# A change to a kernel

A Trainium2 kernel in Tile. Each change is traced through the code before it is run; then its result is given, and at the end why.

## The inputs

From the reference program:

~~~python
D_MODEL = 1024
BATCH = 1
SEQ = 1024
DEPTH = 1
DEC_BATCH = 1
DEC_SEQ = 512
PAST_LEN = 128
HEAD_DIM = 128
N_Q_HEADS = 8
N_KV_HEADS = 2
GROUP = N_Q_HEADS // N_KV_HEADS
Q_WIDTH = N_Q_HEADS * HEAD_DIM
KV_WIDTH = N_KV_HEADS * HEAD_DIM
WINDOW = 128
BLOCK = 128
ROT_DIM = HEAD_DIM // 4
ROPE_THETA = 500000.0
NEG_BIG = -1e30
LRU_WIDTH = 1280
LRU_BLOCKS = 10
LRU_BLOCK_DIM = LRU_WIDTH // LRU_BLOCKS
CONV_WIDTH = 4
CONV_PAD_LEFT = 2
LRU_C = 8.0
N_DIRS = 2
D_FF = ((8 * D_MODEL // 3 + 255) // 256) * 256
EPS = 1e-6
IN_WIDTH = Q_WIDTH + 2 * KV_WIDTH + 2 * LRU_WIDTH + 2 * D_MODEL
kernel_name = "hybrid_swa_rglru_parallel_encoder"
_drawn_inputs = setup_inputs
def setup_inputs(seed: int = 0) -> dict:
    key = jax.random.key(seed)
    ks = jax.random.split(key, 24)
    f32 = jnp.float32
    def nrm(k, shape, fan_in):
        return jax.random.normal(k, shape, f32) * (fan_in ** -0.5)
    def gain(k):
        return 1.0 + 0.05 * jax.random.normal(k, (DEPTH, D_MODEL), f32)
    a0 = jax.random.uniform(ks[12], (DEPTH, N_DIRS, LRU_WIDTH), f32, 0.9, 0.999)
    sig = a0 ** (1.0 / LRU_C)
    lam = jnp.log(sig) - jnp.log1p(-sig)
    return {
        "x_prompt": jax.random.normal(ks[0], (BATCH, SEQ, D_MODEL), f32),
        "x_sample": jax.random.normal(ks[1], (DEC_BATCH, DEC_SEQ, D_MODEL), f32),
        "norm_mix_pre": gain(ks[2]),
        "w_in": nrm(ks[3], (DEPTH, D_MODEL, IN_WIDTH), D_MODEL),
        "attn_sink": 0.5 * jax.random.normal(ks[4], (DEPTH, N_Q_HEADS), f32),
        "conv_w": nrm(ks[5], (DEPTH, CONV_WIDTH, LRU_WIDTH), CONV_WIDTH),
        "conv_b": 0.02 * jax.random.normal(ks[6], (DEPTH, LRU_WIDTH), f32),
        "lru_w_a": nrm(ks[7], (DEPTH, N_DIRS, LRU_BLOCKS, LRU_BLOCK_DIM, LRU_BLOCK_DIM), LRU_BLOCK_DIM),
        "lru_b_a": 0.02 * jax.random.normal(ks[8], (DEPTH, N_DIRS, LRU_WIDTH), f32),
        "lru_w_i": nrm(ks[9], (DEPTH, N_DIRS, LRU_BLOCKS, LRU_BLOCK_DIM, LRU_BLOCK_DIM), LRU_BLOCK_DIM),
        "lru_b_i": 0.02 * jax.random.normal(ks[10], (DEPTH, N_DIRS, LRU_WIDTH), f32),
        "lru_lambda": lam,
        "w_attn_proj": nrm(ks[13], (DEPTH, Q_WIDTH, D_MODEL), Q_WIDTH),
        "w_rec_proj": nrm(ks[14], (DEPTH, LRU_WIDTH, D_MODEL), LRU_WIDTH),
        "w_out": nrm(ks[15], (DEPTH, D_MODEL, D_MODEL), D_MODEL),
        "norm_mix_post": gain(ks[16]),
        "norm_ffn_pre": gain(ks[17]),
        "w_ffn_in": nrm(ks[18], (DEPTH, D_MODEL, 2 * D_FF), D_MODEL),
        "w_ffn_out": nrm(ks[19], (DEPTH, D_FF, D_MODEL), D_FF),
        "norm_ffn_post": gain(ks[20]),
    }
def setup_inputs(seed=0):
    import zlib
    import numpy as np
    out = dict(_drawn_inputs(seed))
    spreads = {}
    factors = {'attn_sink': 8.0, 'lru_b_a': 8.0, 'lru_b_i': 8.0}
    for name, (base, spread) in spreads.items():
        noise = np.random.default_rng([zlib.crc32(name.encode()), seed]).standard_normal(out[name].shape)
        drawn = base * np.exp(spread * noise) if base else spread * noise
        out[name] = __import__('jax').numpy.asarray(drawn.astype(out[name].dtype))
    for name, factor in factors.items():
        out[name] = (out[name] * factor).astype(out[name].dtype)
    return out
~~~

## The kernel

This version passes the check below.

~~~python
from contextlib import ExitStack
import numpy as np
import concourse.bass as bass
import concourse.tile as tile
from concourse import mybir
from concourse._compat import with_exitstack
F32 = mybir.dt.float32
F32R = mybir.dt.float32r
I32 = mybir.dt.int32
AF = mybir.ActivationFunctionType
ALU = mybir.AluOpType
PSUM = bass.MemoryType.PSUM
DRAM = bass.MemoryType.DRAM
D = 1024
KD = 8
T = 1536
CH = 512
SEQS = ((0, 1024), (1024, 512))
NB = 12
HD = 128
NQ = 8
NKV = 2
GRP = 4
NL = 10
FF = 2816
KF = 22
EPS = 1e-6
SCALE = 1.0 / float(np.sqrt(128.0))
NEG = -1e30
BLK_SEQ = [(0, 8)] * 8 + [(8, 12)] * 4
O_CONVW, O_CONVB, O_BA, O_BI, O_LAM = 0, 40, 50, 70, 90
O_NPRE, O_NPOST, O_NFFN, O_NFPOST, O_SINK = 110, 118, 126, 134, 142
NPAR = 150
LN2_HI = 0.693145751953125
LN2_LO = 1.42860682030941723212e-06
LOG2E = 1.4426950408889634
@with_exitstack
def layer(ctx, tc, xT, par, w_z, w_v, w_g, w_pa, w_pr, w_o, w_fi, w_fo, rope, cst, yT):
    nc = tc.nc
    pe, act, dve, pool, sp = nc.tensor, nc.scalar, nc.vector, nc.gpsimd, nc.sync
    ctx.enter_context(tc.manual_schedule())
    def f32(ap):
        return ap.bitcast(F32)
    dram = ctx.enter_context(tc.tile_pool(name="dram", bufs=1, space=DRAM))
    qsp = [dram.tile([128, T], F32, name=f"qsp{h}", tag=f"qsp{h}") for h in range(NQ)]
    ksp = [dram.tile([128, T], F32, name=f"ksp{h}", tag=f"ksp{h}") for h in range(NKV)]
    vsp = dram.tile([128, NB, 256], F32, name="vsp", tag="vsp")
    rsp = [dram.tile([128, T], F32, name=f"rsp{h}", tag=f"rsp{h}") for h in range(NL)]
    gsp = [dram.tile([128, T], F32, name=f"gsp{h}", tag=f"gsp{h}") for h in range(16)]
    asp = [dram.tile([128, T], F32, name=f"asp{h}", tag=f"asp{h}") for h in range(NQ)]
    const = ctx.enter_context(tc.tile_pool(name="const", bufs=1))
    P_ = const.tile([128, NPAR], F32, name="par")
    sp.dma_start(P_, par)
    cs = const.tile([128, 512], F32, name="cst")
    ident = cs[:, 0:128]
    mask = cs[:, 128:512]
    ones = const.tile([128, 128], F32, name="ones")
    dve.memset(ones, 1.0)
    lru = const.tile([128, 4, 20], F32, name="lru")
    negc, halfc = lru[:, 0, :], lru[:, 1, :]
    eps_t = const.tile([128, 1], F32, name="eps_t")
    dve.memset(eps_t, EPS)
    def rstd_from(ps, out, t1, n):
        act.activation(out[:, :n], ps[:, :n], AF.Abs_reciprocal_sqrt, bias=eps_t, scale=1.0 / D)
        dve.tensor_scalar(out=t1[:, n:2 * n], in0=ps[:, :n], scalar1=-0.5 / D, scalar2=-0.5 * EPS,
                          op0=ALU.mult, op1=ALU.add)
        dve.tensor_tensor(out=t1[:, :n], in0=out[:, :n], in1=out[:, :n], op=ALU.mult)
        dve.tensor_tensor(out=t1[:, :n], in0=t1[:, :n], in1=t1[:, n:2 * n], op=ALU.mult)
        dve.scalar_tensor_tensor(out=out[:, :n], in0=t1[:, :n], scalar=1.5, in1=out[:, :n],
                                 op0=ALU.add, op1=ALU.mult)
    def softplus_const(pl):
        def t(nm):
            return pl.tile([128, 20], F32, name=nm)
        ay, kf, f, e, w, w2, p, r = (t(x) for x in ("ay", "kf", "fr", "ee", "ww", "w2", "pp", "rr"))
        ki = pl.tile([128, 20], I32, name="ki")
        lam = P_[:, O_LAM:O_LAM + 20]
        dve.tensor_scalar(out=ay, in0=lam, scalar1=-1.0, scalar2=None, op0=ALU.mult)
        dve.tensor_tensor(out=ay, in0=ay, in1=lam, op=ALU.max)
        dve.tensor_scalar(out=ay, in0=ay, scalar1=87.0, scalar2=None, op0=ALU.min)
        dve.tensor_scalar(out=kf, in0=ay, scalar1=LOG2E, scalar2=None, op0=ALU.mult)
        dve.tensor_copy(ki, kf)
        dve.tensor_copy(kf, ki)
        dve.tensor_scalar(out=f, in0=kf, scalar1=LN2_HI, scalar2=None, op0=ALU.mult)
        dve.tensor_tensor(out=f, in0=f, in1=ay, op=ALU.subtract)
        dve.scalar_tensor_tensor(out=f, in0=kf, scalar=LN2_LO, in1=f, op0=ALU.mult, op1=ALU.add)
        fact = [1.0]
        for j in range(1, 12):
            fact.append(fact[-1] * j)
        dve.tensor_scalar(out=p, in0=f, scalar1=1.0 / fact[11], scalar2=1.0 / fact[10],
                          op0=ALU.mult, op1=ALU.add)
        for j in range(9, -1, -1):
            dve.tensor_tensor(out=p, in0=p, in1=f, op=ALU.mult)
            dve.tensor_scalar(out=p, in0=p, scalar1=1.0 / fact[j], scalar2=None, op0=ALU.add)
        dve.tensor_scalar(out=kf, in0=kf, scalar1=-8388608.0, scalar2=127.0 * 8388608.0,
                          op0=ALU.mult, op1=ALU.add)
        dve.tensor_copy(ki, kf)
        dve.tensor_tensor(out=e, in0=p, in1=ki.bitcast(F32), op=ALU.mult)
        dve.tensor_scalar(out=w, in0=e, scalar1=2.0, scalar2=None, op0=ALU.add)
        dve.reciprocal(w, w)
        dve.tensor_tensor(out=w, in0=w, in1=e, op=ALU.mult)
        dve.tensor_tensor(out=w2, in0=w, in1=w, op=ALU.mult)
        dve.tensor_scalar(out=p, in0=w2, scalar1=1.0 / 19.0, scalar2=1.0 / 17.0,
                          op0=ALU.mult, op1=ALU.add)
        for j in (15.0, 13.0, 11.0, 9.0, 7.0, 5.0, 3.0):
            dve.tensor_tensor(out=p, in0=p, in1=w2, op=ALU.mult)
            dve.tensor_scalar(out=p, in0=p, scalar1=1.0 / j, scalar2=None, op0=ALU.add)
        dve.tensor_tensor(out=p, in0=p, in1=w2, op=ALU.mult)
        dve.tensor_tensor(out=p, in0=p, in1=w, op=ALU.mult)
        dve.tensor_tensor(out=p, in0=p, in1=w, op=ALU.add)
        dve.tensor_scalar(out=r, in0=lam, scalar1=-1.0, scalar2=0.0, op0=ALU.mult, op1=ALU.max)
        dve.scalar_tensor_tensor(out=r, in0=p, scalar=2.0, in1=r, op0=ALU.mult, op1=ALU.add)
        dve.tensor_scalar(out=negc, in0=r, scalar1=-8.0, scalar2=None, op0=ALU.mult)
        dve.tensor_scalar(out=halfc, in0=r, scalar1=4.0, scalar2=None, op0=ALU.mult)
    wp = ctx.enter_context(tc.tile_pool(name="wp", bufs=1))
    sides = {}
    def wpair(nm):
        t = wp.tile([128, 2, 1024], F32R, name=nm, tag="w", bufs=3)
        return t[:, 0, :], t[:, 1, :]
    def split(x, hi, lo, eng):
        act.activation(hi, x, AF.Copy)
        eng.tensor_tensor(out=lo, in0=x, in1=f32(hi), op=ALU.subtract)
    class Stream:
        def __init__(self, specs):
            self.specs, self.raws, self.hls = specs, {}, {}
            self.nl = self.ns = self.i = 0
        def load_to(self, j):
            while self.nl < min(j, len(self.specs)):
                src = self.specs[self.nl][0]
                n = src.shape[1]
                r = wp.tile([128, 1024], F32, name=f"wr{self.nl}", tag="wraw", bufs=3)
                sp.dma_start(r[:, :n], src)
                self.raws[self.nl] = r[:, :n]
                self.nl += 1
        def split_to(self, j):
            while self.ns < min(j, len(self.specs)):
                self.load_to(self.ns + 1)
                _, alloc, eng = self.specs[self.ns]
                x = self.raws.pop(self.ns)
                n = x.shape[1]
                hi, lo = alloc(f"w{self.ns}")
                split(x, hi[:, :n], lo[:, :n], eng)
                self.hls[self.ns] = (hi, lo)
                self.ns += 1
        def next(self, ls=2):
            self.split_to(self.i + 1)
            w = self.hls.pop(self.i)
            self.i += 1
            self.ahead(ls)
            return w
        def ahead(self, ls=2):
            self.split_to(self.i + ls)
            self.load_to(self.ns + 3)
    def mm3(ps, ws, rhs, start=True, stop=True):
        for _ in mm3_steps(ps, ws, rhs, start, stop):
            pass
    def mm3_steps(ps, ws, rhs, start=True, stop=True):
        n = len(ws)
        for k, (wh, wl) in enumerate(ws):
            xh, xl = rhs[k]
            pe.matmul(ps, wh, xh, start=start and k == 0, stop=False)
            pe.matmul(ps, wh, xl, start=False, stop=False)
            pe.matmul(ps, wl, xh, start=False, stop=stop and k == n - 1)
            yield
    def wk(w, nk=8, m=128):
        return [(w[0][:, k * m:(k + 1) * m], w[1][:, k * m:(k + 1) * m]) for k in range(nk)]
    ZK, ZQ, ZRX, ZRG, ZGA = 0, 2, 10, 20, 30
    NHALF = 4
    cpools = {}
    def unit(nm, tag="u1"):
        return cpools[tag].tile([128, 2, CH], F32R, name=nm, tag=tag)
    def upair(nm):
        return [unit(f"{nm}{x}").rearrange("p a b -> p (a b)") for x in "hl"]
    def bpair(nm):
        t = b0.tile([128, 2, 1024], F32R, name=nm, tag="bw", bufs=1)
        return t[:, 0, :], t[:, 1, :]
    specs = [(w_v[j], wpair, pool) for j in range(2)] + [(w_z[ZK], wpair, pool), (w_z[ZK + 1], bpair, pool)]
    specs += [(w_z[ZQ + j], wpair, pool) for j in range(NQ)]
    for n in range(NL):
        specs += [(w_z[ZRX + n], wpair, pool), (w_z[ZRG + n], wpair, pool), (w_g[n], wpair, pool)]
    specs += [(w_z[ZGA + j], wpair, pool) for j in range(16)]
    for c in range(3):
        for m in range(0, KD, 4):
            specs += [(w_pa[m + i], wpair, pool) for i in range(4)]
            for i in range(4):
                specs += [(w_pr[m + i, :, 0:1024], wpair, pool), (w_pr[m + i, :, 1024:1280], wpair, pool)]
        specs += [(w_o[m], wpair if m < 3 else upair, dve) for m in range(KD)]
        for j in range(KF):
            specs += [(w_fi[j], upair if 2 <= j < NHALF else wpair, pool),
                      (w_fi[KF + j], upair if 1 <= j < NHALF else wpair, pool)]
        for m in range(KD):
            specs += [(w_fo[m, :, 0:1024], wpair, pool), (w_fo[m, :, 1024:2048], wpair, pool),
                      (w_fo[m, :, 2048:2816], wpair, pool)]
    ws = Stream(specs)
    hp_cm = tc.tile_pool(name="hp", bufs=1, side="right")
    hp = hp_cm.__enter__()
    H = [[hp.tile([128, 2, CH], F32R, name=f"h{k}_{c}") for k in range(KD)] for c in range(3)]
    def hs(c, lo=0, hi=CH):
        return [(H[c][k][:, 0, lo:hi], H[c][k][:, 1, lo:hi]) for k in range(KD)]
    b0_cm = tc.tile_pool(name="b0", bufs=2, reuse_waits="tile")
    b0 = b0_cm.__enter__()
    ps0_cm = tc.tile_pool(name="ps0", bufs=6, space=PSUM)
    ps0 = ps0_cm.__enter__()
    xs = {}
    def load_x(c, k0, k1):
        for k in range(k0, k1):
            x = b0.tile([128, CH], F32, name=f"x{c}_{k}", tag="x", bufs=10)
            sp.dma_start(x, xT[k * 128:(k + 1) * 128, c * CH:(c + 1) * CH])
            xs[c, k] = x
    for hf in range(2):
        for k in range(KD):
            if hf == 0:
                xs[0, k] = b0.tile([128, CH], F32, name=f"x0_{k}", tag="x", bufs=10)
            sp.dma_start(xs[0, k][:, hf * 256:hf * 256 + 256], xT[k * 128:(k + 1) * 128, hf * 256:hf * 256 + 256])
        if hf == 0:
            ws.load_to(2)
    ws.load_to(3)
    load_x(1, 0, 2)
    rope_t = b0.tile([32, 2, 1024], F32, name="rope_t", bufs=1)
    sp.dma_start(rope_t, rope)
    sp.dma_start(cs, cst)
    def stats_in(c, t0=0, t1=CH):
        acc = b0.tile([128, CH], F32, name=f"acc{c}_{t0}", tag="acc")[:, t0:t1]
        for k in range(KD):
            x = xs[c, k][:, t0:t1]
            if k == 0:
                act.activation(acc, x, AF.Square)
            else:
                sq = b0.tile([128, CH], F32, name=f"sq{c}_{k}", tag="sq")[:, t0:t1]
                act.activation(sq, x, AF.Square)
                dve.tensor_tensor(out=acc, in0=acc, in1=sq, op=ALU.add)
        return acc
    def rstd_in(c, acc, n=CH):
        ps = ps0.tile([128, CH], F32, name=f"pst{c}", tag="st", bufs=1)
        pe.matmul(ps[:, :n], ones, acc, start=True, stop=True)
        rstd = b0.tile([128, CH], F32, name=f"rstd{c}", tag="rstd")
        t1 = b0.tile([128, 2 * CH], F32, name=f"nt{c}", tag="nt", bufs=1)
        rstd_from(ps, rstd, t1, n)
        return rstd[:, :n]
    def norm_in(c, rstd, t0=0, t1=CH, eng=pool):
        for k in range(KD + 1):
            if k < KD:
                hf = b0.tile([128, CH], F32, name=f"hf{c}_{k}", tag="hf", bufs=3)[:, :t1 - t0]
                dve.scalar_tensor_tensor(out=hf, in0=xs[c, k][:, t0:t1], scalar=P_[:, O_NPRE + k:O_NPRE + k + 1],
                                         in1=rstd, op0=ALU.mult, op1=ALU.mult)
            if k > 0:
                hi, lo = H[c][k - 1][:, 0, t0:t1], H[c][k - 1][:, 1, t0:t1]
                split(prev, hi, lo, eng)
            prev = hf
    def rope_evac(ps, dst, t0, n=CH):
        st = b0.tile([128, CH], F32, name="qst", tag="qst", bufs=3)[:, :n]
        act.activation(st, ps[:, :n], AF.Copy)
        sw = b0.tile([32, CH], F32, name="qsw", tag="qsw", bufs=1)[:, :n]
        p0 = t0 % 1024
        dve.stream_shuffle(sw, st[0:32, :], mask=list(range(16, 32)) + list(range(16)))
        dve.tensor_tensor(out=sw, in0=sw, in1=rope_t[:, 1, p0:p0 + n], op=ALU.mult)
        dve.tensor_tensor(out=st[0:32, :], in0=st[0:32, :], in1=rope_t[:, 0, p0:p0 + n], op=ALU.mult)
        dve.tensor_tensor(out=st[0:32, :], in0=st[0:32, :], in1=sw, op=ALU.add)
        pool.dma_start(dst[:, t0:t0 + n], st)
    def v_block(b):
        ps = ps0.tile([128, 256], F32, name=f"psv{b}", tag="z")
        xr = []
        for k in range(KD):
            wt, o = wvt[k // 4], (k % 4) * 256
            xr.append((wt[0][:, o:o + 256], wt[1][:, o:o + 256]))
        mm3(ps, hs(b // 4, (b % 4) * 128, (b % 4) * 128 + 128), xr)
        st = b0.tile([128, 256], F32, name="vst", tag="vst", bufs=3)
        act.activation(st, ps, AF.Copy)
        pool.dma_start(vsp[:, b, :], st)
    def k_part(j, t0, n):
        ps = ps0.tile([128, CH], F32, name=f"psk{j}_{t0}", tag="z")
        c, o = t0 // CH, t0 % CH
        mm3(ps[:, :n], wk(wkq[j]), hs(c, o, o + n))
        rope_evac(ps, ksp[j], t0, n)
    acc = stats_in(0, 0, 256)
    rstd = rstd_in("0a", acc, 256)
    wvt = [ws.next(0) for _ in range(2)]
    norm_in(0, rstd, 0, 256, dve)
    acc = stats_in(0, 256, 512)
    v_block(0)
    v_block(1)
    rstd = rstd_in("0b", acc, 256)
    wkq = [ws.next(0) for _ in range(2)]
    norm_in(0, rstd, 256, 512, dve)
    load_x(1, 2, 8)
    acc = stats_in(1)
    for j in range(2):
        k_part(j, 0, 256)
    v_block(2)
    v_block(3)
    rstd = rstd_in(1, acc)
    norm_in(1, rstd)
    load_x(2, 0, 8)
    for j in range(2):
        k_part(j, 256, 256)
    acc = stats_in(2)
    for b in range(4, 8):
        v_block(b)
    rstd = rstd_in(2, acc)
    norm_in(2, rstd)
    for j in range(2):
        k_part(j, 512, CH)
    for b in range(8, 12):
        v_block(b)
    ws.ahead(2)
    for j in range(2):
        k_part(j, 1024, CH)
    softplus_const(b0)
    for dst in qsp:
        w = ws.next()
        for c in range(3):
            ps = ps0.tile([128, CH], F32, name=f"psq{c}", tag="z")
            mm3(ps, wk(w), hs(c))
            rope_evac(ps, dst, c * CH)
    ps0_cm.__exit__(None, None, None)
    b0_cm.__exit__(None, None, None)
    la_cm = tc.tile_pool(name="la", bufs=1, reuse_waits="tile")
    la = la_cm.__enter__()
    psA_cm = tc.tile_pool(name="psA", bufs=8, space=PSUM, reuse_waits="tile")
    psA = psA_cm.__enter__()
    rx = la.tile([128, 1541], F32, name="rx")
    pool.memset(rx[:, 0:2], 0.0)
    pool.memset(rx[:, 1026:1028], 0.0)
    pool.memset(rx[:, 1540:1541], 0.0)
    RXC = (2, 514, 1028)
    RXS = ((0, 0, 1024), (1026, 1024, 512))
    def chain_gates(n, gps, xc):
        R, I = {}, {}
        for d in range(2):
            for nm, dic, off in (("r", R, O_BA), ("i", I, O_BI)):
                dic[d] = la.tile([128, T], F32, name=f"{nm}{n}_{d}", tag=f"{nm}{d}")
                for c in range(3):
                    act.activation(dic[d][:, c * CH:(c + 1) * CH], gps[(d, nm, c)], AF.Sigmoid,
                                   bias=P_[:, off + d * NL + n:off + d * NL + n + 1])
            dve.tensor_tensor(out=I[d], in0=I[d], in1=xc, op=ALU.mult)
        return R, I
    def chain_coeffs(n, R, I):
        S = {}
        for d in range(2):
            S[d] = la.tile([128, T], F32, name=f"s{n}_{d}", tag=f"s{d}")
            act.activation(S[d], R[d], AF.Tanh, scale=halfc[:, d * NL + n:d * NL + n + 1])
        for d in range(2):
            act.activation(R[d], R[d], AF.Exp, scale=negc[:, d * NL + n:d * NL + n + 1])
        for d in range(2):
            act.activation(S[d], S[d], AF.Sqrt)
        for d in range(2):
            dve.tensor_tensor(out=I[d], in0=I[d], in1=S[d], op=ALU.mult)
            dve.scalar_tensor_tensor(out=I[d], in0=R[d], scalar=1.0, in1=I[d], op0=ALU.add, op1=ALU.mult)
        return S
    def chain_scan(n, R, I, S):
        for d in range(2):
            for s0, sl in SEQS:
                o, a, u = (x[:, s0:s0 + sl] for x in (S[d], R[d], I[d]))
                if d == 1:
                    o, a, u = o[:, ::-1], a[:, ::-1], u[:, ::-1]
                dve.tensor_tensor_scan(out=o, data0=a, data1=u, initial=0.0, op0=ALU.mult, op1=ALU.add)
    def chain_out(n, S, gel):
        pool.tensor_tensor(out=S[0], in0=S[0], in1=S[1], op=ALU.add)
        pool.tensor_tensor(out=S[0], in0=S[0], in1=gel, op=ALU.mult)
        pool.dma_start(rsp[n], S[0])
    pend = None
    for n in range(NL):
        w = ws.next()
        pss = []
        for c in range(3):
            ps = psA.tile([128, CH], F32, name=f"prx{n}_{c}", tag="z")
            mm3(ps, wk(w), hs(c))
            pss.append(ps)
        if pend:
            pend += (chain_coeffs(*pend[:3]),)
        for c in range(3):
            act.activation(rx[:, RXC[c]:RXC[c] + CH], pss[c], AF.Copy)
        xc = la.tile([128, T], F32, name=f"xc{n}", tag="xc")
        xh = la.tile([128, T], F32R, name=f"xh{n}", tag="xh")
        xl = la.tile([128, T], F32R, name=f"xl{n}", tag="xl")
        cw = [P_[:, O_CONVW + 4 * n + j:O_CONVW + 4 * n + j + 1] for j in range(4)]
        for r0, s0, sl in RXS:
            dve.tensor_scalar(out=xc[:, s0:s0 + sl], in0=rx[:, r0:r0 + sl], scalar1=cw[0],
                              scalar2=P_[:, O_CONVB + n:O_CONVB + n + 1], op0=ALU.mult, op1=ALU.add)
            for j in range(1, 4):
                dve.scalar_tensor_tensor(out=xc[:, s0:s0 + sl], in0=rx[:, r0 + j:r0 + j + sl], scalar=cw[j],
                                         in1=xc[:, s0:s0 + sl], op0=ALU.mult, op1=ALU.add)
            act.activation(xh[:, s0:s0 + sl], xc[:, s0:s0 + sl], AF.Copy)
        for r0, s0, sl in RXS:
            dve.tensor_tensor(out=xl[:, s0:s0 + sl], in0=xc[:, s0:s0 + sl], in1=f32(xh[:, s0:s0 + sl]),
                              op=ALU.subtract)
        if pend:
            chain_scan(*pend[:3], pend[4])
        w = ws.next()
        gel = la.tile([128, T], F32, name=f"gel{n}", tag="gel", bufs=2)
        for c in range(3):
            ps = psA.tile([128, CH], F32, name=f"prg{n}_{c}", tag="z")
            mm3(ps, wk(w), hs(c))
            act.activation(gel[:, c * CH:(c + 1) * CH], ps, AF.Gelu_apprx_tanh)
        w = ws.next()
        if pend:
            chain_out(n - 1, pend[4], pend[3])
        gps = {}
        for j in range(4):
            for c in range(3):
                ps = psA.tile([128, CH], F32, name=f"pg{n}_{j}_{c}", tag="z")
                mm3(ps, [(w[0][:, j * 128:(j + 1) * 128], w[1][:, j * 128:(j + 1) * 128])],
                    [(xh[:, c * CH:(c + 1) * CH], xl[:, c * CH:(c + 1) * CH])])
                gps[(j // 2, "ri"[j % 2], c)] = ps
        pend = (n, *chain_gates(n, gps, xc), gel)
    S_last = chain_coeffs(*pend[:3])
    chain_scan(*pend[:3], S_last)
    chain_out(NL - 1, S_last, pend[3])
    psA_cm.__exit__(None, None, None)
    la_cm.__exit__(None, None, None)
    b1_cm = tc.tile_pool(name="b1", bufs=2, reuse_waits="tile")
    b1 = b1_cm.__enter__()
    ps1_cm = tc.tile_pool(name="ps1", bufs=1, space=PSUM, reuse_waits="tile")
    ps1 = ps1_cm.__enter__()
    def gates():
        for j in range(16):
            w = ws.next()
            for c in range(3):
                ps = ps1.tile([128, CH], F32, name=f"pgt{j}_{c}", tag="z", bufs=3)
                for _ in mm3_steps(ps, wk(w), hs(c)):
                    yield
                st = cpools["g"].tile([128, CH], F32, name=f"gst{j}_{c}", tag="gst", bufs=2)
                act.activation(st, ps, AF.Sigmoid)
                pool.dma_start(gsp[j][:, c * CH:(c + 1) * CH], st)
    CHB = [(0, 5), (3, 8), (8, 12)]
    GROUPS = [(kv, c) for c in range(3) for kv in range(2)]
    def att_load(kv, c):
        b_lo, b_hi = CHB[c]
        nb = b_hi - b_lo
        def load(nm, src):
            r = b1.tile([128, 640], F32, name=f"{nm}{kv}{c}", tag="braw", bufs=2)
            n = src.shape[1] * (src.shape[2] if len(src.shape) > 2 else 1)
            sp.dma_start(r[:, :n] if len(src.shape) == 2 else r[:, :n].rearrange("p (b d) -> p b d", d=128), src)
            return r[:, :n]
        def qsrc(g):
            return qsp[kv * GRP + g][:, c * CH:(c + 1) * CH]
        kr = load("kr", ksp[kv][:, b_lo * 128:b_hi * 128])
        vr = load("vr", vsp[:, b_lo:b_hi, kv * 128:(kv + 1) * 128])
        yield
        kh = b1.tile([128, 2, 640], F32R, name=f"kh{kv}{c}", tag="kh", bufs=1)
        split(kr, kh[:, 0, :nb * 128], kh[:, 1, :nb * 128], dve)
        qr = [load("qr0", qsrc(0))]
        yield
        vh = b1.tile([128, 2, 640], F32R, name=f"vh{kv}{c}", tag="vh", bufs=2)
        split(vr, vh[:, 0, :nb * 128], vh[:, 1, :nb * 128], dve)
        qr.append(load("qr1", qsrc(1)))
        yield
        qs = []
        for g in range(GRP):
            qh = b1.tile([128, 2, CH], F32R, name=f"qh{kv}{c}{g}", tag="qh", bufs=6)
            split(qr[g], qh[:, 0, :], qh[:, 1, :], dve)
            qs.append(qh)
            if g < 2:
                qr.append(load(f"qr{g + 2}", qsrc(g + 2)))
            if g < GRP - 1:
                yield
        yield {"b_lo": b_lo, "k": kh, "v": vh.rearrange("p a (b d) -> p a b d", d=128), "q": qs}
    def att_scores(kv, c, b, d, out):
        s0, s1 = BLK_SEQ[b]
        w0, w1 = max(b - 1, s0), min(b + 2, s1)
        n = (w1 - w0) * 128
        mo = (w0 - (b - 1)) * 128
        sm = b1.tile([128, 4, 4], F32, name=f"sm{kv}{b}", tag="sm", bufs=4)
        Ps = []
        for g in range(GRP):
            ps = ps1.tile([128, 384], F32, name=f"pss{kv}{b}{g}", tag="s", bufs=2)
            qo = (b - 4 * c) * 128
            ko = (w0 - d["b_lo"]) * 128
            qh, kh = d["q"][g], d["k"]
            mm3(ps[:, :n], [(qh[:, 0, qo:qo + 128], qh[:, 1, qo:qo + 128])],
                [(kh[:, 0, ko:ko + n], kh[:, 1, ko:ko + n])])
            p = b1.tile([128, 384], F32, name=f"p{kv}{b}{g}", tag="p", bufs=5)
            dve.tensor_tensor_reduce(out=p[:, :n], in0=ps[:, :n], in1=mask[:, mo:mo + n], scale=SCALE,
                                     scalar=P_[:, O_SINK + kv * GRP + g:O_SINK + kv * GRP + g + 1],
                                     op0=ALU.add, op1=ALU.max, accum_out=sm[:, 0, g:g + 1])
            dve.tensor_scalar(out=sm[:, 0, g:g + 1], in0=sm[:, 0, g:g + 1], scalar1=-1.0, scalar2=None, op0=ALU.mult)
            act.activation(p[:, :n], p[:, :n], AF.Exp, bias=sm[:, 0, g:g + 1], accum_out=sm[:, 1, g:g + 1])
            Ps.append(p)
            yield
        dve.tensor_tensor(out=sm[:, 2, :], in0=P_[:, O_SINK + kv * GRP:O_SINK + (kv + 1) * GRP], in1=sm[:, 0, :],
                          op=ALU.add)
        act.activation(sm[:, 2, :], sm[:, 2, :], AF.Exp)
        dve.tensor_tensor(out=sm[:, 3, :], in0=sm[:, 1, :], in1=sm[:, 2, :], op=ALU.add)
        dve.reciprocal(sm[:, 3, :], sm[:, 3, :])
        for g in range(GRP):
            dve.tensor_scalar(out=Ps[g][:, :n], in0=Ps[g][:, :n], scalar1=sm[:, 3, g:g + 1], scalar2=None, op0=ALU.mult)
        out.append((kv, c, b, w0, w1, Ps, d))
    def att_trans(kv, c, b, w0, w1, Ps, d, out):
        pts = []
        for j in range(w1 - w0):
            pt = ps1.tile([128, 512], F32, name=f"pt{kv}{b}{j}", tag="t", bufs=2)
            for g in range(GRP):
                pe.transpose(pt[:, g * 128:(g + 1) * 128], Ps[g][:, j * 128:(j + 1) * 128], ident)
            p2 = b1.tile([128, 2, 512], F32R, name=f"p2{kv}{b}{j}", tag="p2", bufs=3)
            act.activation(p2[:, 0, :], pt, AF.Copy)
            dve.tensor_tensor(out=p2[:, 1, :], in0=pt, in1=f32(p2[:, 0, :]), op=ALU.subtract)
            pts.append(p2)
            yield
        out.append((kv, c, b, w0, w1, pts, d))
    def att_pv(kv, c, b, w0, w1, pts, d):
        ps = ps1.tile([128, 512], F32, name=f"po{kv}{b}", tag="o", bufs=1)
        vh = d["v"]
        o = w0 - d["b_lo"]
        for _ in mm3_steps(ps, [(vh[:, 0, o + j, :], vh[:, 1, o + j, :]) for j in range(w1 - w0)],
                           [(p[:, 0, :], p[:, 1, :]) for p in pts]):
            yield
        st = b1.tile([128, GRP, 128], F32, name=f"ast{kv}{b}", tag="ast", bufs=2)
        act.activation(st, ps.rearrange("p (g q) -> p g q", q=128), AF.Copy)
        for g in range(GRP):
            pool.dma_start(asp[kv * GRP + g][:, b * 128:(b + 1) * 128], st[:, g, :])
    def attention():
        d = None
        ld = att_load(*GROUPS[0])
        for _ in range(7):
            d = next(ld)
            yield
        s1 = None
        for i, (kv, c) in enumerate(GROUPS):
            for b in range(4 * c, 4 * c + 4):
                o1, o2 = [], []
                if s1 is not None:
                    for _ in att_trans(*s1, o2):
                        if b == 4 * c:
                            d = next(ld, None) or d
                        yield
                if b == 4 * c:
                    for x in ld:
                        d = x or d
                yield from att_scores(kv, c, b, d, o1)
                s1 = o1[0]
                if o2:
                    for _ in att_pv(*o2[0]):
                        if b == 4 * c + 3 and i + 1 < len(GROUPS):
                            next(ld)
                        yield
                if b == 4 * c + 1 and i + 1 < len(GROUPS):
                    ld = att_load(*GROUPS[i + 1])
                    next(ld)
        o2 = []
        yield from att_trans(*s1, o2)
        yield from att_pv(*o2[0])
    def split_unit(x, u):
        split(x, u[:, 0, :], u[:, 1, :], dve)
        return u[:, 0, :], u[:, 1, :]
    ga, at = gates(), attention()
    A_STEPS = 7 + 6 * 16 + 68 + 68 + 1
    Z0, Z_STEPS = 40, 13 * 24
    cpools["g"] = b1
    for i in range(Z0):
        next(ga)
    ia = 0
    for i in range(Z_STEPS - Z0):
        next(ga)
        while ia * (Z_STEPS - Z0) < (i + 1) * A_STEPS and ia < A_STEPS:
            next(at, None)
            ia += 1
    for _ in at:
        pass
    b1_cm.__exit__(None, None, None)
    pre_cm = tc.tile_pool(name="pre", bufs=1, reuse_waits="tile")
    pre = pre_cm.__enter__()
    def ar_src(c, k):
        return (asp[k] if k < 8 else rsp[k - 8])[:, c * CH:(c + 1) * CH]
    AR, raws = [], []
    cpools["g"] = pre
    for i in range(3 * 24):
        next(ga, None)
        if i % 4 == 0 and i < 64:
            r = pre.tile([128, CH], F32, name=f"arr{i}", tag="arr", bufs=2)
            sp.dma_start(r, ar_src(0, i // 4))
            raws.append(r)
        if i % 4 == 3 and len(AR) < 16:
            k = len(AR)
            AR.append(split_unit(raws[k], pre.tile([128, 2, CH], F32R, name=f"ar0_{k}")))
    for _ in ga:
        pass
    ps1_cm.__exit__(None, None, None)
    hp_cm.__exit__(None, None, None)
    cp = ctx.enter_context(tc.tile_pool(name="cp", bufs=1, side="right", reuse_waits="tile"))
    u2p = ctx.enter_context(tc.tile_pool(name="u2", bufs=10, side="right", reuse_waits="tile"))
    psC = ctx.enter_context(tc.tile_pool(name="psC", bufs=7, space=PSUM, reuse_waits="tile"))
    cpools["u2"] = u2p
    def t2(nm, tag, bufs):
        return cp.tile([128, CH], F32, name=nm, tag=tag, bufs=bufs)
    def th(nm, tag, bufs):
        return cp.tile([128, 256], F32, name=nm, tag=tag, bufs=bufs)
    def halves(u, hf):
        return u[0][:, hf * 256:(hf + 1) * 256], u[1][:, hf * 256:(hf + 1) * 256]
    class Norm:
        def __init__(self, nm, n):
            self.nm, self.n, self.k = nm, n, 0
            self.acc = [th(f"acc{nm}{i}", "acc", 2) for i in range(n // 256)]
        def add(self, src, eng):
            for i, a in enumerate(self.acc):
                x = src[:, i * 256:(i + 1) * 256]
                if self.k == 0:
                    act.activation(a, x, AF.Square)
                else:
                    sq = th(f"sq{self.nm}", "sq", 3)
                    act.activation(sq, x, AF.Square)
                    eng.tensor_tensor(out=a, in0=a, in1=sq, op=ALU.add)
            self.k += 1
        def rstd(self):
            rs = []
            for i, a in enumerate(self.acc):
                ps = psC.tile([128, CH], F32, name=f"st{self.nm}", tag="st", bufs=1)
                pe.matmul(ps[:, :256], ones, a, start=True, stop=True)
                r = th(f"r{self.nm}", "rst", 2)
                rstd_from(ps, r, t2(f"t{self.nm}", "gat", 4), 256)
                rs.append(r)
            return rs
    def both_norms(c, hf, mix, X, H2, n1):
        sl = slice(hf * 256, (hf + 1) * 256)
        r, = n1.rstd()
        yield
        n2 = Norm(f"b{c}{hf}", 256)
        for m in range(KD):
            dve.scalar_tensor_tensor(out=mix[m][:, sl], in0=mix[m][:, sl], scalar=P_[:, O_NPOST + m:O_NPOST + m + 1],
                                     in1=r, op0=ALU.mult, op1=ALU.mult)
            dve.tensor_tensor(out=X[m][:, sl], in0=X[m][:, sl], in1=mix[m][:, sl], op=ALU.add)
            n2.add(X[m][:, sl], dve)
            if m % 2 == 1:
                yield
        r, = n2.rstd()
        yield
        prev = None
        for m in range(KD + 1):
            if m < KD:
                h = th(f"hf{c}{hf}{m}", "sq", 3)
                dve.scalar_tensor_tensor(out=h, in0=X[m][:, sl], scalar=P_[:, O_NFFN + m:O_NFFN + m + 1], in1=r,
                                         op0=ALU.mult, op1=ALU.mult)
            if m > 0:
                split(prev, H2[m - 1][:, 0, sl], H2[m - 1][:, 1, sl], dve)
            prev = h
            if m % 2 == 0 and m:
                yield
    def last_norm(c, fo, X, n3):
        rs = n3.rstd()
        yield
        for m in range(KD):
            for i in range(2):
                f = fo[m][:, i * 256:(i + 1) * 256]
                dve.scalar_tensor_tensor(out=f, in0=f, scalar=P_[:, O_NFPOST + m:O_NFPOST + m + 1], in1=rs[i],
                                         op0=ALU.mult, op1=ALU.mult)
            pool.tensor_tensor(out=fo[m], in0=fo[m], in1=X[m], op=ALU.add)
            sp.dma_start(yT[m * 128:(m + 1) * 128, c * CH:(c + 1) * CH], fo[m])
            yield
    def ar_load(c, ahead):
        while len(raws) < min(len(AR) + ahead, 18):
            r = t2(f"arr{c}_{len(raws)}", "gat", 4)
            sp.dma_start(r, ar_src(c, len(raws)))
            raws.append(r)
    fin = iter(())
    for c in range(3):
        c0, c1 = c * CH, (c + 1) * CH
        def ar_next():
            ar_load(c, 1)
            k = len(AR)
            AR.append(split_unit(raws[k], unit(f"ar{c}_{k}", "u1" if c else "u2")))
            ar_load(c, 2)
        M = []
        for m in range(0, KD, 4):
            pas = []
            for i in range(4):
                w = ws.next()
                ps = psC.tile([128, CH], F32, name=f"pa{c}_{m + i}", tag="z")
                mm3(ps, wk(w), AR[:8])
                pas.append(ps)
                if m == 0:
                    for _ in range(4):
                        if len(AR) < 18:
                            ar_next()
                next(fin, None)
                next(fin, None)
            for i in range(4):
                g1, g2 = t2(f"ga{c}_{m + i}", "gat", 4), t2(f"gr{c}_{m + i}", "gat", 4)
                sp.dma_start(g1, gsp[m + i][:, c0:c1])
                sp.dma_start(g2, gsp[8 + m + i][:, c0:c1])
                w1 = ws.next()
                ps = psC.tile([128, CH], F32, name=f"pr{c}_{m + i}", tag="z")
                mm3(ps, wk(w1), AR[8:16], stop=False)
                w2 = ws.next()
                mm3(ps, wk(w2, 2), AR[16:18], start=False)
                dve.tensor_tensor(out=g1, in0=g1, in1=pas[i], op=ALU.mult)
                dve.tensor_tensor(out=g2, in0=g2, in1=ps, op=ALU.mult)
                dve.tensor_tensor(out=g2, in0=g2, in1=g1, op=ALU.add)
                u = unit(f"M{c}_{m + i}", "u2")
                act.activation(u[:, 0, :], g2, AF.Copy)
                dve.tensor_tensor(out=u[:, 1, :], in0=g2, in1=f32(u[:, 0, :]), op=ALU.subtract)
                M.append((u[:, 0, :], u[:, 1, :]))
                next(fin, None)
        for _ in fin:
            pass
        if c == 0:
            pre_cm.__exit__(None, None, None)
            cpools["u1"] = ctx.enter_context(tc.tile_pool(name="u1", bufs=20, reuse_waits="tile"))
        AR, raws = [], []
        X = []
        for m in range(KD):
            x = t2(f"xr{c}_{m}", "x2", 8)
            sp.dma_start(x, xT[m * 128:(m + 1) * 128, c0:c1])
            X.append(x)
        mix = [t2(f"mx{c}_{m}", "mx", 8) for m in range(KD)]
        H2 = None
        wo = []
        gen = iter(())
        STEPS = (1, 1, 2, 1, 1, 1, 1, 2)
        for hf in range(2):
            n1 = Norm(f"a{c}{hf}", 256)
            for m in range(KD):
                if hf == 0:
                    wo.append(ws.next(min(2, KD - 1 - m)))
                ps = psC.tile([128, CH], F32, name=f"pw{c}_{hf}{m}", tag="z")
                mm3(ps[:, :256], wk(wo[m]), [halves(u, hf) for u in M])
                act.activation(mix[m][:, hf * 256:(hf + 1) * 256], ps[:, :256], AF.Copy)
                n1.add(ps[:, :256], dve)
                for _ in range(STEPS[m]):
                    next(gen, None)
                if hf and m in (3, 5, 7):
                    ws.ahead((m - 1) // 2)
            for _ in gen:
                pass
            if hf == 0:
                H2 = [unit(f"H2{c}_{m}") for m in range(KD)]
            gen = both_norms(c, hf, mix, X, H2, n1)
        Fr = []
        def glu(j, hf, pg, pu, u):
            sl = slice(0, CH) if hf is None else slice(hf * 256, (hf + 1) * 256)
            n = CH if hf is None else 256
            s = t2(f"sl{c}_{j}", "gat", 4)[:, :n]
            act.activation(s, pg[:, :n], AF.Silu)
            dve.tensor_tensor(out=s, in0=s, in1=pu[:, :n], op=ALU.mult)
            act.activation(u[:, 0, sl], s, AF.Copy)
            dve.tensor_tensor(out=u[:, 1, sl], in0=s, in1=f32(u[:, 0, sl]), op=ALU.subtract)
        H2r = [(u[:, 0, :], u[:, 1, :]) for u in H2]
        wf = []
        for hf in range(2):
            late = []
            for j in range(NHALF):
                if hf == 0:
                    Fr.append(unit(f"F{c}_{j}", "u2"))
                    wf.append([])
                pgu = []
                for i in range(2):
                    if hf == 0:
                        wf[j].append(ws.next(min(3, 2 * (NHALF - j) - 1 - i)))
                    ps = psC.tile([128, CH], F32, name=f"fh{c}_{j}{i}", tag="z")
                    mm3(ps[:, :256], wk(wf[j][i]), [halves(u, hf) for u in H2r])
                    pgu.append(ps)
                    for _ in range(STEPS[2 * j + i] if hf == 0 else 0):
                        next(gen, None)
                late.append((j, hf, *pgu, Fr[j]))
                if hf or j >= 2:
                    for x in late:
                        glu(*x)
                    late = []
                if hf:
                    ws.ahead(2)
            for _ in gen:
                pass
        for j in range(NHALF, KF):
            pgu = []
            for i in range(2):
                w = ws.next()
                ps = psC.tile([128, CH], F32, name=f"ff{c}_{j}{i}", tag="z")
                mm3(ps, wk(w), H2r)
                pgu.append(ps)
            Fr.append(unit(f"F{c}_{j}", "u2" if j < 10 else "u1"))
            glu(j, None, *pgu, Fr[j])
        Fs = [(u[:, 0, :], u[:, 1, :]) for u in Fr]
        n3 = Norm(f"c{c}", CH)
        fo = [t2(f"fo{c}_{m}", "mx", 8) for m in range(KD)]
        for m in range(KD):
            ps = psC.tile([128, CH], F32, name=f"pf{c}_{m}", tag="z")
            for i in range(3):
                w = ws.next()
                mm3(ps, wk(w, (8, 8, 6)[i]), Fs[8 * i:8 * i + 8], start=i == 0, stop=i == 2)
            act.activation(fo[m], ps, AF.Copy)
            n3.add(ps, pool if m < KD - 1 else dve)
            if c < 2:
                ar_load(c + 1, 2)
                k = len(AR)
                AR.append(split_unit(raws[k], unit(f"ar{c + 1}_{k}")))
        fin = last_norm(c, fo, X, n3)
    for _ in fin:
        pass
def _wtiles(w, mt=128):
    k, m = w.shape
    return np.ascontiguousarray(
        w.reshape(k // 128, 128, m // mt, mt).transpose(2, 1, 0, 3)).reshape(m // mt, 128, (k // 128) * mt)
def _cols(v):
    return np.ascontiguousarray(v.reshape(-1, 128).T)
def kernel(**inputs):
    import concourse.bacc as bacc
    from concourse.bass_utils import run_bass_kernel_spmd
    a = {k: np.asarray(v) for k, v in inputs.items()}
    x = np.concatenate([a["x_prompt"][0], a["x_sample"][0]], axis=0)
    xT = np.ascontiguousarray(x.T)
    w_in = a["w_in"][0]
    wt = _wtiles(w_in)
    order = list(range(8, 10)) + list(range(0, 8)) + list(range(12, 48))
    w_z = np.ascontiguousarray(wt[order])
    w_v = np.ascontiguousarray(
        w_in[:, 1280:1536].reshape(2, 4, 128, 256).transpose(0, 2, 1, 3)).reshape(2, 128, 1024)
    ga = np.stack([a["lru_w_a"][0], a["lru_w_i"][0]], axis=1)
    w_g = np.ascontiguousarray(ga.transpose(2, 3, 0, 1, 4)).reshape(10, 128, 512)
    sink = np.broadcast_to(a["attn_sink"][0][None, :], (128, 8))
    conv_w = a["conv_w"][0].reshape(4, 10, 128).transpose(2, 1, 0).reshape(128, 40)
    par = np.ascontiguousarray(np.concatenate([
        conv_w, _cols(a["conv_b"][0]), _cols(a["lru_b_a"][0]), _cols(a["lru_b_i"][0]), _cols(a["lru_lambda"][0]),
        _cols(a["norm_mix_pre"][0]), _cols(a["norm_mix_post"][0]), _cols(a["norm_ffn_pre"][0]),
        _cols(a["norm_ffn_post"][0]), sink], axis=1))
    half = 16
    inv = np.power(500000.0, -(np.arange(half, dtype=np.float32) / np.float32(half)).astype(np.float64)).astype(np.float32)
    pos = np.arange(1024).astype(np.float32)
    ang = (inv[:, None] * pos[None, :]).astype(np.float64)
    co, si = np.cos(ang).astype(np.float32), np.sin(ang).astype(np.float32)
    rope = np.ascontiguousarray(np.stack([np.concatenate([co, co]), np.concatenate([-si, si])], axis=1))
    q = np.arange(128)[:, None]
    k = np.arange(384)[None, :] - 128
    mask = np.where(np.abs(k - q) <= 128, np.float32(0), np.float32(NEG)).astype(np.float32)
    cst = np.ascontiguousarray(np.concatenate(
        [np.eye(128, dtype=np.float32), mask], axis=1))
    arrays = {
        "xT": xT, "par": par, "w_z": w_z, "w_v": w_v, "w_g": w_g,
        "w_pa": _wtiles(a["w_attn_proj"][0]), "w_pr": _wtiles(a["w_rec_proj"][0]),
        "w_o": _wtiles(a["w_out"][0]), "w_fi": _wtiles(a["w_ffn_in"][0]), "w_fo": _wtiles(a["w_ffn_out"][0]),
        "rope": rope, "cst": cst,
    }
    nc = bacc.Bacc("TRN2", target_bir_lowering=False, num_devices=1)
    args = [nc.dram_tensor(n, v.shape, mybir.dt.from_np(v.dtype), kind="ExternalInput").ap() for n, v in arrays.items()]
    args.append(nc.dram_tensor("yT", (D, T), F32, kind="ExternalOutput").ap())
    with tile.TileContext(nc) as tc:
        layer(tc, *args)
    r = run_bass_kernel_spmd(nc, [arrays], core_ids=[0])
    y = np.ascontiguousarray(r.results[0]["yT"].T)
    return (np.ascontiguousarray(y[:1024]).reshape(1, 1024, 1024), np.ascontiguousarray(y[1024:]).reshape(1, 512, 1024))
~~~

## The check

Each version is built for the chip and then run in the instruction-level simulator with its race detector on. The run must end, and the outputs must be finite and agree with the reference within bounds. A version can fail by a data race, a semaphore race, a deadlock, NaN or inf, wrong values, a read of memory that it has not written, or a refusal by the build. The simulator fills memory that was never written with NaN and refuses most reads of bytes that still belong to an earlier tile. Tile gives a tile its slot at its first write; tiles of one tag take their slots in the order in which the code first writes them, while other ready work may be reordered; a deadlock over slots is found when the kernel is built. The race detector takes semaphore waits and drains, with what follows from them, as order. Queue order serves between TensorE's matmuls and transposes, except in the row-tile case below; on another engine it does not order a compute instruction's write after an earlier compute instruction's read, whatever the distance. It also counts as data races, when nothing orders them, two engines on one PSUM bank and 32-partition quadrant, reads included; two matmuls from different row tiles of one tiling mode into one bank and quadrant; and two Pool instructions in which different Q7 cores both read or both write the same 16 partitions, the cores being counted from each operand's start partition. A wait on an engine's compute instruction covers its earlier compute instructions. Most reads of SBUF or PSUM bytes last written under another tensor's name are refused, padding included.

## Change 1, to the kernel above

~~~diff
--- before.py
+++ after.py
@@ -60,14 +60,14 @@
     negc, halfc = lru[:, 0, :], lru[:, 1, :]
     eps_t = const.tile([128, 1], F32, name="eps_t")
     dve.memset(eps_t, EPS)
+    def rstd_from2(ps, out, t1, t2):
+        act.activation(out, ps, AF.Abs_reciprocal_sqrt, bias=eps_t, scale=1.0 / D)
+        dve.tensor_scalar(out=t2, in0=ps, scalar1=-0.5 / D, scalar2=-0.5 * EPS, op0=ALU.mult, op1=ALU.add)
+        dve.tensor_tensor(out=t1, in0=out, in1=out, op=ALU.mult)
+        dve.tensor_tensor(out=t1, in0=t1, in1=t2, op=ALU.mult)
+        dve.scalar_tensor_tensor(out=out, in0=t1, scalar=1.5, in1=out, op0=ALU.add, op1=ALU.mult)
     def rstd_from(ps, out, t1, n):
-        act.activation(out[:, :n], ps[:, :n], AF.Abs_reciprocal_sqrt, bias=eps_t, scale=1.0 / D)
-        dve.tensor_scalar(out=t1[:, n:2 * n], in0=ps[:, :n], scalar1=-0.5 / D, scalar2=-0.5 * EPS,
-                          op0=ALU.mult, op1=ALU.add)
-        dve.tensor_tensor(out=t1[:, :n], in0=out[:, :n], in1=out[:, :n], op=ALU.mult)
-        dve.tensor_tensor(out=t1[:, :n], in0=t1[:, :n], in1=t1[:, n:2 * n], op=ALU.mult)
-        dve.scalar_tensor_tensor(out=out[:, :n], in0=t1[:, :n], scalar=1.5, in1=out[:, :n],
-                                 op0=ALU.add, op1=ALU.mult)
+        rstd_from2(ps[:, :n], out[:, :n], t1[:, :n], t1[:, n:2 * n])
     def softplus_const(pl):
         def t(nm):
             return pl.tile([128, 20], F32, name=nm)
@@ -589,38 +589,50 @@
         def __init__(self, nm, n):
             self.nm, self.n, self.k = nm, n, 0
             self.acc = [th(f"acc{nm}{i}", "acc", 2) for i in range(n // 256)]
+        def square(self, src):
+            self.sq = []
+            for i, a in enumerate(self.acc):
+                sq = a if self.k == 0 else th(f"sq{self.nm}", "sq", 3)
+                act.activation(sq, src[:, i * 256:(i + 1) * 256], AF.Square)
+                self.sq.append(sq)
+            self.k += 1
+        def accumulate(self, eng=dve):
+            for a, sq in zip(self.acc, self.sq):
+                if sq is not a:
+                    eng.tensor_tensor(out=a, in0=a, in1=sq, op=ALU.add)
         def add(self, src, eng):
+            self.square(src)
+            self.accumulate(eng)
+        def rstd(self):
+            n = 256 * len(self.acc)
+            ps = psC.tile([128, CH], F32, name=f"st{self.nm}", tag="st", bufs=1)
             for i, a in enumerate(self.acc):
-                x = src[:, i * 256:(i + 1) * 256]
-                if self.k == 0:
-                    act.activation(a, x, AF.Square)
-                else:
-                    sq = th(f"sq{self.nm}", "sq", 3)
-                    act.activation(sq, x, AF.Square)
-                    eng.tensor_tensor(out=a, in0=a, in1=sq, op=ALU.add)
-            self.k += 1
-        def rstd(self):
-            rs = []
-            for i, a in enumerate(self.acc):
-                ps = psC.tile([128, CH], F32, name=f"st{self.nm}", tag="st", bufs=1)
-                pe.matmul(ps[:, :256], ones, a, start=True, stop=True)
-                r = th(f"r{self.nm}", "rst", 2)
-                rstd_from(ps, r, t2(f"t{self.nm}", "gat", 4), 256)
-                rs.append(r)
-            return rs
+                pe.matmul(ps[:, i * 256:(i + 1) * 256], ones, a, start=True, stop=True)
+            r = t2(f"r{self.nm}", "rst", 1)[:, :n]
+            t1 = t2(f"t{self.nm}", "gat", 4)
+            if n == 256:
+                rstd_from(ps, r, t1, n)
+            else:
+                t3 = t2(f"u{self.nm}", "gat", 4)
+                rstd_from2(ps, r, t1, t3)
+            return r
     def both_norms(c, hf, mix, X, H2, n1):
         sl = slice(hf * 256, (hf + 1) * 256)
-        r, = n1.rstd()
+        r = n1.rstd()
         yield
         n2 = Norm(f"b{c}{hf}", 256)
-        for m in range(KD):
-            dve.scalar_tensor_tensor(out=mix[m][:, sl], in0=mix[m][:, sl], scalar=P_[:, O_NPOST + m:O_NPOST + m + 1],
-                                     in1=r, op0=ALU.mult, op1=ALU.mult)
-            dve.tensor_tensor(out=X[m][:, sl], in0=X[m][:, sl], in1=mix[m][:, sl], op=ALU.add)
-            n2.add(X[m][:, sl], dve)
+        for m in range(KD + 2):
+            if m < KD:
+                dve.tensor_tensor(out=mix[m][:, sl], in0=mix[m][:, sl], in1=r, op=ALU.mult)
+            if 0 < m <= KD:
+                dve.tensor_tensor(out=X[m - 1][:, sl], in0=X[m - 1][:, sl], in1=mix[m - 1][:, sl], op=ALU.add)
+            if m > 1:
+                n2.accumulate()
+            if 0 < m <= KD:
+                n2.square(X[m - 1][:, sl])
             if m % 2 == 1:
                 yield
-        r, = n2.rstd()
+        r = n2.rstd()
         yield
         prev = None
         for m in range(KD + 1):
@@ -634,13 +646,10 @@
             if m % 2 == 0 and m:
                 yield
     def last_norm(c, fo, X, n3):
-        rs = n3.rstd()
+        r = n3.rstd()
         yield
         for m in range(KD):
-            for i in range(2):
-                f = fo[m][:, i * 256:(i + 1) * 256]
-                dve.scalar_tensor_tensor(out=f, in0=f, scalar=P_[:, O_NFPOST + m:O_NFPOST + m + 1], in1=rs[i],
-                                         op0=ALU.mult, op1=ALU.mult)
+            dve.tensor_tensor(out=fo[m], in0=fo[m], in1=r, op=ALU.mult)
             pool.tensor_tensor(out=fo[m], in0=fo[m], in1=X[m], op=ALU.add)
             sp.dma_start(yT[m * 128:(m + 1) * 128, c * CH:(c + 1) * CH], fo[m])
             yield
@@ -703,7 +712,7 @@
         H2 = None
         wo = []
         gen = iter(())
-        STEPS = (1, 1, 2, 1, 1, 1, 1, 2)
+        STEPS = (1, 1, 2, 1, 1, 1, 2, 2)
         for hf in range(2):
             n1 = Norm(f"a{c}{hf}", 256)
             for m in range(KD):
@@ -711,7 +720,8 @@
                     wo.append(ws.next(min(2, KD - 1 - m)))
                 ps = psC.tile([128, CH], F32, name=f"pw{c}_{hf}{m}", tag="z")
                 mm3(ps[:, :256], wk(wo[m]), [halves(u, hf) for u in M])
-                act.activation(mix[m][:, hf * 256:(hf + 1) * 256], ps[:, :256], AF.Copy)
+                act.activation(mix[m][:, hf * 256:(hf + 1) * 256], ps[:, :256], AF.Copy,
+                               scale=P_[:, O_NPOST + m:O_NPOST + m + 1])
                 n1.add(ps[:, :256], dve)
                 for _ in range(STEPS[m]):
                     next(gen, None)
@@ -739,15 +749,22 @@
                 if hf == 0:
                     Fr.append(unit(f"F{c}_{j}", "u2"))
                     wf.append([])
-                pgu = []
-                for i in range(2):
-                    if hf == 0:
+                if hf == 0:
+                    for i in range(2):
                         wf[j].append(ws.next(min(3, 2 * (NHALF - j) - 1 - i)))
-                    ps = psC.tile([128, CH], F32, name=f"fh{c}_{j}{i}", tag="z")
-                    mm3(ps[:, :256], wk(wf[j][i]), [halves(u, hf) for u in H2r])
-                    pgu.append(ps)
-                    for _ in range(STEPS[2 * j + i] if hf == 0 else 0):
+                pgu = [psC.tile([128, CH], F32, name=f"fh{c}_{j}{i}", tag="z") for i in range(2)]
+                gens = [mm3_steps(pgu[i][:, :256], wk(wf[j][i]), [halves(u, hf) for u in H2r]) for i in range(2)]
+                if j == 0:
+                    for _ in zip(*gens, strict=True):
+                        pass
+                    for _ in range(STEPS[0] + STEPS[1] if hf == 0 else 0):
                         next(gen, None)
+                else:
+                    for i in range(2):
+                        for _ in gens[i]:
+                            pass
+                        for _ in range(STEPS[2 * j + i] if hf == 0 else 0):
+                            next(gen, None)
                 late.append((j, hf, *pgu, Fr[j]))
                 if hf or j >= 2:
                     for x in late:
@@ -774,7 +791,7 @@
             for i in range(3):
                 w = ws.next()
                 mm3(ps, wk(w, (8, 8, 6)[i]), Fs[8 * i:8 * i + 8], start=i == 0, stop=i == 2)
-            act.activation(fo[m], ps, AF.Copy)
+            act.activation(fo[m], ps, AF.Copy, scale=P_[:, O_NFPOST + m:O_NFPOST + m + 1])
             n3.add(ps, pool if m < KD - 1 else dve)
             if c < 2:
                 ar_load(c + 1, 2)
~~~

### Trace

1. Hunks in order.
- H1: `rstd_from2` takes four APs; `rstd_from` slices and calls it.
- H2: `Norm.add` becomes `square` plus `accumulate` (tags "acc" 2, "sq" 3). `rstd` uses one "st" bank, one "rst" tile [128,512] with bufs 1, and one or two "gat" tiles.
- H3: `both_norms` runs m 0..9, skewed; the NPOST gain leaves.
- H4: `last_norm` does one multiply over 512 columns.
- H5: `STEPS[6]` goes from 1 to 2.
- H6, H8: the Copy out of PSUM gets a [128,1] `scale` from `P_`.
- H7: for j=0 the two "z" groups interleave; both `ws.next` come before the matmuls.

2. H1. The same five instructions act on the same slices. `eps_t` and the scalars are unchanged.

3. H2, two groups in one bank. For n3, n=512: matmul 0 writes `ps[:,0:256]` and matmul 1 writes `ps[:,256:512]`, both with `start=True`. Does the second spoil the first? The Trainium skill, "PSUM — Partial Sum Buffer", states that the first-matmul flag clears the written bits and leaves the data. Group 0 is complete and nothing adds to it later, so both halves hold their sums. `rstd_from2(ps, r, t1, t3)` has four [128,512] operands. ScalarE and VectorE both read `ps`, with no data dependency between them. Tile's bank tracking within one tensor serializes that pair.

4. Space. "rst" was 2×1 KiB and is now 1×2 KiB. No tag grows.

5. "rst" with one slot. Is an older `r` read after a newer one is written?
- hf=0: n1's `r` is read at m=0..7; `n2.rstd()` comes after m=9. n2's `r` is read in the final loop.
- The next generator starts only after `for _ in gen: pass`.
- n3's `r` is read in `fin`, which `for _ in fin: pass` drains before the next chunk's wo phase.

The lifetimes are disjoint in program order.

6. H3 by hand.
- m=0: mix0*=r.
- m=1: mix1*=r, X0+=mix0, square(X0) into acc (k=0).
- m=2: `accumulate` skips, since `sq is a`; then square(X1).
- m=3: adds sq(X1), squares X2.
- m=8: X7+=mix7, adds sq(X6), squares X7.
- m=9: adds sq(X7).

All eight squares are summed once. Yields: 1, then 5 (m=1,3,5,7,9), then 1, then 4 (m=2,4,6,8), total 11. The old total was 10, and the new STEPS sum is 1+1+2+1+1+1+2+2=11, so they match.

7. "sq" ring of 3 in the hf=1 wo loop. A n2 square now stays live across a yield. A is n1's square, added at once; B is n2's; h is the norm output.
- m=0: next 1, rstd; no allocation.
- m=1: A1; gen m0, m1.
- m=2: A2; B1, B2, B3, B4, each older B added before the next is written. B4 stays live.
- m=3: A3; add B4, B5, add B5, B6.
- m=4: A4; add B6, B7, add B7.
- m=5: A5; `n2.rstd()`.
- m=6: A6; h0..h4, with h3 split before the yield; h4 stays live.
- m=7: A7; h5, then split(h4).

At the tightest point h4, A7 and h5 hold three slots. In a strict ring h5 takes h3's slot, whose readers were issued earlier. h6 takes h4's slot after split(h4). No writer waits on a later reader.

8. "acc" ring of 2. a0 is freed by the matmul in next 1 (hf=1, m=0). a1 is first written at m=0; b0 is first written at m=1 and takes a0's slot. b1 follows a1's `rstd` and b0's matmul. n3's two tiles come after b1's matmul. The order holds.

9. "gat" ring of 4 in n3.rstd, now run at the next chunk's m=0, i=0. At that point AR holds 8 entries. `ar_load(c+1,2)` left raws at 9 (raw 8 unsplit). The four `ar_next` calls split 8..11 and load up to raws=14, so raws 12 and 13 are live.
`rstd_from2` first writes t3, then t1, the reverse of allocation order. The old code also took two "gat" tiles, but one after the other; now both are live together: raw12, raw13, t3, t1 make exactly 4. t3 and t1 take the slots of raws 10 and 11, already split.
At i=1, split(raw12) comes first, then raw14 takes raw12's slot. For c=2 no raws are live. The ring is full and has no cycle.

10. H6, H8 values. `mix` = gain·ps, then ×r, equal to the old (mix·gain)·r. `n1.add(ps[:, :256])` and `n3.add(ps)` still square the unscaled PSUM, so the statistics are right. `P_` is loaded at the start. Is a pointer scale legal with Copy? The Trainium skill, "ScalarE: Activation LUTs", gives scale as an immediate or a [128,1] pointer for ACTIVATE. "ScalarE activation tables" warns that Copy gets its own operand handling in the back end, without saying what it refuses. No bias is passed. This point stays open as a small risk of refusal.

11. H7, weights. With hf=0, is pulling both weights before any matmul safe for tag "w" (3 slots)? The specs give fi0 w, fi22 w, fi1 w, fi23 u, and then u for j=2,3. Entering the phase, `ws.ahead(3)` at m=7 has split fi0, fi22 and fi1; these wait on wo0..2, whose last matmuls are at hf=1, m=0..2, before the `ahead` calls at m=3,5,7.
With base index 0, `next(3)` at i=0 splits up to 4 and at i=1 up to 5: upairs only. The caps 2·(4−j)−1−i stop the splits at index 8. So no further "w" tile is written in hf=0.

12. H7, "u1" (20 slots). In hf=0: H2 8, five ffn upairs 10, total 18. The five wo upairs have all their matmuls issued before any ffn upair split, so those slots free. The total allocation order is unchanged, except that one split now precedes a matmul group it does not depend on.

13. H7, interleave. `zip(*gens, strict=True)` alternates k steps between pgu0 and pgu1, two live tiles in different banks, so the start flags do not touch each other. Each generator yields after its matmuls. After 8 rounds the first stops, strict confirms that the second stops, and all 24 matmuls of each are issued.
- hf=0, j=0 reads H2 half 0. The 11 nexts of step 7 reach the yield at m=8, after split(h7).
- hf=1 reads half 1 after the drain.
- "z" slots: with `late` held until j=2, six tiles are live of 7. `glu` waits on nothing later.

14. `STEPS` in the ffn hf=0 loop: 2, 2+1, 1+1, 2+2 = 11. The generator's h tiles are the only "sq" users there, and X half 1 and mix half 1 are complete before it starts. `glu`'s "gat" tiles are freed at once. `n2.rstd()` takes one "gat" tile, with no raws live.

15. H4. The two DVE multiplies become one over the same bytes of `fo[m]`, reading `r`. The Pool add and the store depend on it through Tile's tracking. Both SBUF inputs start at partition 0.

16. Weighing. No certain fault was found. The riskiest new access is the t3/t1 pair filling the "gat" ring beside raws 12 and 13; `ar_load(c, 2)` closes it by capping unsplit raws at two. Next is the second `start=True` in the "st" bank, closed because nothing accumulates there. The remaining risk is a builder refusal of Copy with a pointer scale. The version is expected to pass.

Verdict before the run: it passes the check (chance of passing: 80 in 100).

### Result

The version passed the check.

## Why change 1 passed

A near version deadlocked:

~~~text
DeadlockException: Deadlock detected!
Tile tc0_12169 (needed by I-12173, InstTensorTensor from kernel.py::66) is waiting for a slot of tag 'gat' of pool 'cp' (bufs=4); all of that tag's slots are held by arr1_12_12158, arr1_13_12163, rc0_12168, uc0_12170.
If the tiles on a line above must be live at the same time, raise bufs= for their tag or give some of them another tag.
  line 849, in kernel: with tile.TileContext(nc) as tc:
~~~

From that version to this one:

~~~diff
--- before.py
+++ after.py
@@ -609,5 +609,5 @@
             for i, a in enumerate(self.acc):
                 pe.matmul(ps[:, i * 256:(i + 1) * 256], ones, a, start=True, stop=True)
-            r = (th if n == 256 else t2)(f"r{self.nm}", "rst" if n == 256 else "gat", 2 if n == 256 else 4)
+            r = t2(f"r{self.nm}", "rst", 1)[:, :n]
             t1 = t2(f"t{self.nm}", "gat", 4)
             if n == 256:
~~~

The tightest place is `n3.rstd()`, run by the first `next(fin, None)` of the next chunk. Four `ar_next` calls have split raws 8 to 11, and `ar_load(c, 2)` has left raws 12 and 13 unsplit in tag "gat" (4 slots). `rstd_from2` needs `t3` and `t1` live together, which makes exactly 4. `r = t2(f"r{self.nm}", "rst", 1)[:, :n]` keeps `r` out of that tag. The single "rst" slot is free by then, because each generator is drained before the next one writes its `r`.

The near version put the 512-wide `r` in "gat". The message lists the holders as arr1_12_12158, arr1_13_12163, rc0_12168 and uc0_12170, with tc0_12169 waiting as a fifth. The message places I-12173 at kernel.py::66, which by the line numbers of the diff is `dve.tensor_tensor(out=t1, in0=out, in1=out, op=ALU.mult)`, the first write of `t1`. rc0 and uc0 are released only by instructions that need `t1`. The two raws are split in a later `ar_next`, whose `dve` subtract the code issues after I-12173 on the same engine; the message shows both still holding their slots.

The rule comes from the message: tiles of one tag that must be live together cannot outnumber `bufs`. That deadlock was found at the build, so it gave no program. The passing version was not run on a chip.

The trace in hindsight. Step 9 decided it: raws 12 and 13 plus `t3` and `t1` fill four "gat" slots, and the near version's message names the same raws.

Step 12, "one split now precedes a matmul group", is false: two per chunk do, at j=0 (`split_to(5)`, which splits index 4 in step 11's count) and j=1 (`split_to(7)`, which splits index 6). Step 14, "h tiles are the only "sq" users there", is false: `n2.square` takes seven "sq" tiles in the same generator.

The slot assignments in steps 7 and 9 assumed a strict ring, and step 3 rested on Tile's bank tracking. The result settles step 10's doubt for the build and the simulator: Copy with a pointer scale is accepted.

To carry over. When a change merges sequential helper calls into one wider call or moves a tile to another tag, count that tag's live tiles where the code really runs, prefetched tiles included, against `bufs`. For code in a generator, that point is the `next` call that drives it.
